# A change to a kernel

A Trainium2 kernel in raw Bass. Each change is traced through the code before it is run; then its result is given, and at the end why.

## The inputs

From the reference program:

~~~python
D_MODEL = 1024
BATCH = 1
SEQ = 512
DEPTH = 2
DEC_BATCH = 8
DEC_SEQ = 1
PAST_LEN = 1024
PAGE_SIZE = 128
N_HEADS = 16
QK_NOPE = 64
QK_ROPE = 32
V_HEAD = 64
Q_LORA = 384
KV_LORA = 256
ROPE_THETA = 10000.0
ATTN_SCALE = (QK_NOPE + QK_ROPE) ** -0.5
Q_BLOCK = 128
POOL_WINDOWS = (2, 4, 8, 16)
N_POOL_GROUPS = len(POOL_WINDOWS)
POOL_GROUP_WIDTH = D_MODEL // N_POOL_GROUPS
POOL_CTX = max(POOL_WINDOWS) - 1
N_EXPERTS = 16
N_EXPERT_GROUPS = 4
EXPERTS_PER_GROUP = N_EXPERTS // N_EXPERT_GROUPS
TOP_K = 2
D_EXPERT = 512
N_MIXERS = 2
N_MLA_LAYERS = (DEPTH + 1) // 2
N_POOL_LAYERS = DEPTH // 2
ALPHA = (2 * DEPTH) ** 0.25
BETA = (8 * DEPTH) ** -0.25
LN_EPS = 1e-5
RMS_EPS = 1e-6
kernel_name = 'mla_pool_hybrid_shared_router_moe_deepnorm_step'
~~~

The reference program's inputs, by name, type and shape:

~~~text
x_prompt: float32 [1, 512, 1024]
x_sample: float32 [8, 1, 1024]
cache_ckv: float32 [1, 80, 128, 256]
cache_krope: float32 [1, 80, 128, 32]
state_pool: float32 [1, 8, 15, 1024]
page_table: int32 [8, 8]
w_dq: float32 [1, 1024, 384]
g_q: float32 [1, 384]
w_uq: float32 [1, 384, 1536]
w_dkv: float32 [1, 1024, 288]
g_kv: float32 [1, 256]
w_uk: float32 [1, 256, 16, 64]
w_uv: float32 [1, 256, 16, 64]
w_o: float32 [1, 1024, 1024]
w_pool: float32 [1, 4, 256, 256]
pool_scale: float32 [1, 1024]
w_router: float32 [1024, 16]
router_bias: float32 [16]
w_gate: float32 [2, 16, 1024, 512]
w_up: float32 [2, 16, 1024, 512]
w_down: float32 [2, 16, 512, 1024]
ln1_g: float32 [2, 1024]
ln1_b: float32 [2, 1024]
ln2_g: float32 [2, 1024]
ln2_b: float32 [2, 1024]
~~~

## The kernel

This version passes the check below. Parts that the changes do not touch are left out, as marked.

~~~python
from contextlib import ExitStack
import numpy as np
import concourse.bass as bass
from concourse import mybir
D = 1024
SEQ = 512
DB = 8
TOK = SEQ + DB
P = 128
NT = SEQ // P + 1
KD = D // P
H, NOPE, ROPE, VH = 16, 64, 32, 64
PAIRS = H // 2
QL, KVL = 384, 256
MQ, MKV = QL // P, KVL // P
HQ = NOPE + ROPE
PAGE, NPAGES, NPHYS = 128, 8, 80
PAST = PAGE * NPAGES
# ... lines 19 to 36 left out
AXX = mybir.AxisListType.X
def rows_of(i):
    return P if i < NT - 1 else DB
def constants():
# ... lines 41 to 51 left out
    put("ident", np.eye(P))
# ... lines 53 to 62 left out
    def natural(t):
        out = np.zeros((P, NT, half), np.float32)
        for j in range(NT):
            out[:rows_of(j), j] = t[P * j:P * j + rows_of(j)]
# ... lines 67 to 70 left out
    put("own_sample", np.broadcast_to(np.where(np.eye(DB) > 0, 0.0, BIG)[None], (H, DB, DB)))
# ... lines 72 to 102 left out
def build(nc, t, consts_shape, place):
    ctx = ExitStack()
    with ctx:
# ... lines 106 to 110 left out
        X = sb("X", [P, NT, D])
        gb = sb("gb", [P, 4, D])
# ... lines 113 to 117 left out
        PS = ctx.enter_context(nc.psum_tensor("PS", [P, 4096], F32))
        def view(buf, off, *dims):
            n = int(np.prod(dims))
            ap = buf[:, off:off + n]
# ... lines 122 to 126 left out
        def const(name):
            off, dims = place[name]
            if len(dims) == 3:
                n = int(np.prod(dims))
                return C[:, off:off + n].rearrange("p (a b c) -> p a b c", a=dims[0], b=dims[1])
            return view(C, off, *dims)
        def bank(b, *dims, off=0):
            return view(PS, 512 * b + off, *(dims or (512,)))
        ident, ones, before = const("ident"), const("ones"), const("before")
# ... lines 136 to 139 left out
        before_e, earlier, prefer = const("before_e"), const("earlier"), const("prefer")
# ... lines 141 to 162 left out
        wuk = view(R1, 8280, MKV, P)
# ... lines 164 to 168 left out
        kpT = view(R1, 9216, 3, PAST)
# ... lines 170 to 176 left out
        qlat = view(arena, 9216, MKV, DB, H)
        olat = view(arena, 9472, MKV, DB, H)
        ps_s = view(arena, 9728, PAST + DB)
        psT_s = view(arena, 10760, NPAGES + 1, H)
        wuv = view(arena, 11328, MKV, D)
        cq = view(arena, 13376, MQ, TOK)
        qs = view(arena, 7000, PAIRS, 16)
        qr = view(arena, 14936, DB, H)
# ... lines 185 to 221 left out
        mv = view(small, 126, NT, 2)
        std, rstd, nmr = view(small, 136, NT), view(small, 141, NT), view(small, 146, NT)
        ca, cb = view(small, 152, NT), view(small, 158, NT)
        qb = [view(arena, 10904 + 48 * s, 3, H) for s in range(3)]
        onat = view(arena, 13376, KVL)
# ... lines 227 to 239 left out
        gb_ld = [[sem(f"gb{w + 1}_ld_{L}") for w in range(2)] for L in range(2)]
# ... lines 241 to 249 left out
        kraw_zero, kv_ps, kv_ss, kv_std, kv_ready, kr_ready, ck_ps, ck_ev = (
            sem(n) for n in ("kraw_zero", "kv_ps", "kv_ss", "kv_std", "kv_ready", "kr_ready",
# ... lines 252 to 259 left out
        ql_ps, qb_set, tp_ps, sc_ps, new_masked, smin_set, sexp_set, sinv_set = (
            sem(n) for n in ("ql_ps", "qb_set", "tp_ps", "sc_ps", "new_masked", "smin_set",
                             "sexp_set", "sinv_set"))
        tp_ev = [sem("tp_ev_dve"), sem("tp_ev_act")]
        spT_ps, spT_ev, pv_ps, onat_set, ol_ps, ol_ev, uv_ps, uv_ev = (
            sem(n) for n in ("spT_ps", "spT_ev", "pv_ps", "onat_set", "ol_ps", "ol_ev", "uv_ps", "uv_ev"))
        mix_ps = sem("mix_ps")
        ln_z, ln_agg, ln_std, ln_rstd, ln_nrm, ln_gam, ln_out = (
            [sem(f"{n}_{L}") for L in range(2)]
            for n in ("ln_z", "ln_agg", "ln_std", "ln_rstd", "ln_nrm", "ln_gam", "ln_out"))
# ... lines 270 to 275 left out
            two = ("wg_ld", "wu_ld", "wd_ld", "xe_ld", "y_st", "gate_ps", "up_ps", "down_ps")
            one = ("xeT_set", "sg_set", "h_set", "y_set")
            return {n: [sem(f"{n}{s}_{L}") for s in range(2)] for n in two} | {n: sem(f"{n}_{L}") for n in one}
        S = [expert_sems(0), expert_sems(1)]
        block = ctx.enter_context(nc.Block())
# ... lines 281 to 286 stand in the diff
            return min(4 - i, 4) if i > 1 else 4
        def hold(eng, s, value):
            eng.wait_ge(s, value)
            if not isinstance(value, int):
                eng.sem_inc(passed, 1)
        @block.sync
        def _(sp):
            sp.dma_start(C[:, 0:P], t["consts"][:, 0:P]).then_inc(x_ld[0], 16)
            for i in range(4):
                sp.dma_start(X[:, i, :], t["x_prompt"][0, P * i:P * (i + 1), :]).then_inc(x_ld[i], 16)
            sp.dma_start(X[0:DB, 4, :], t["x_sample"][:, 0, :]).then_inc(x_ld[4], 16)
# ... lines 298 to 304 left out
            def load_pair(j):
                sp.dma_start(wqn, t["w_uq"][0].rearrange("(m p) n -> p m n", p=P)[:, :, bass.ds(2 * HQ * j, 2 * HQ)]
                             ).then_inc(wqn_ld, 16)
                sp.dma_start(wuk, t["w_uk"][0].rearrange("(m p) h d -> p m (h d)", p=P)[:, :, bass.ds(P * j, P)]
# ... lines 309 to 313 left out
            sp.dma_start(gb[:, 0, :], bcast(t["ln1_g"][0])).then_inc(gb_ld[0][0], 16)
            sp.dma_start(gb[:, 1, :], bcast(t["ln1_b"][0])).then_inc(gb_ld[0][0], 16)
            sp.dma_start(gb[:, 2, :], bcast(t["ln2_g"][0])).then_inc(gb_ld[0][1], 16)
            sp.dma_start(gb[:, 3, :], bcast(t["ln2_b"][0])).then_inc(gb_ld[0][1], 16)
            sp.dma_start(wo, t["w_o"][0].rearrange("(k p) n -> p k n", p=P)).then_inc(wo_ld, 16)
            sp.wait_ge(kv_ready, NT)
            sp.wait_ge(kr_ready, 1)
# ... lines 321 to 329 left out
            def load_pages(b, s):
                for n in range(NPAGES):
                    page = sp.value_load(page_ids[0:1, bass.ds(b * NPAGES + n, 1)], min_val=0, max_val=NPHYS - 1)
                    sp.dma_start(ckp[s][:, n, :], t["cache_ckv"][0, bass.ds(page, 1), :, :].rearrange("a p d -> (a p) d")
# ... lines 334 to 339 left out
            with sp.Fori(2, PAIRS) as j:
# ... lines 341 to 343 left out
                sp.dma_start(xs[bass.ds(ZSTEP * CAP * (j - 2), ZSTEP * CAP), :].rearrange("(a p) d -> p a d", p=CAP),
# ... lines 345 to 353 left out
            def load_expert(L, e, s, gate_free=None, up_free=None, down_free=None):
# ... lines 355 to 357 left out
                sp.dma_start(wg[s], t["w_gate"][L, bass.ds(e, 1), :, :].rearrange("a (p k) f -> p (a k) f", p=P)
# ... lines 359 to 361 left out
                sp.dma_start(wu[s], t["w_up"][L, bass.ds(e, 1), :, :].rearrange("a (p k) f -> p (a k) f", p=P)
# ... lines 363 to 365 left out
                sp.dma_start(wd[s], t["w_down"][L, bass.ds(e, 1), :, :].rearrange("a (k p) d -> p (a k) d", p=P)
                             ).then_inc(q["wd_ld"][s], 16)
            for L in range(2):
# ... lines 369 to 372 left out
                else:
# ... lines 374 to 378 left out
                    sp.wait_ge(ln_out[0], 2 * NT)
                    sp.dma_start(t["o_pool_p"][0, 0, :, :], X[P - CTX:P, 3, :]).then_inc(pool_out, 16)
                    sp.dma_start(t["o_pool_s"][0, :, CTX - 1, :], X[0:DB, 4, :]).then_inc(pool_out, 16)
# ... lines 382 to 384 left out
                with sp.Fori(1, nh) as u:
                    for s in range(2):
                        ex = sp.value_load(tile_ids[0:1, bass.ds(2 * u + s, 1)], min_val=0, max_val=E - 1)
                        load_expert(L, ex, 1 - s, (q["gate_ps"][s], u), (q["up_ps"][s], 2 * u), (q["down_ps"][s], u))
            for i in range(4):
                sp.wait_ge(ln_out[1], NT + i + 1)
                sp.dma_start(t["o_y_p"][0, P * i:P * (i + 1), :], X[:, i, :]).then_inc(out_st, 16)
            sp.wait_ge(ln_out[1], 2 * NT)
            sp.dma_start(t["o_y_s"][:, 0, :], X[0:DB, 4, :]).then_inc(out_st, 16)
# ... lines 394 to 396 left out
        def _(pe):
# ... lines 398 to 404 left out
            def transpose_x(i, g, b):
                n = rows_of(i)
                for kk in range(4):
                    last = nc.tensor.transpose(bank(b, 4, P)[:, kk, 0:n], X[0:n, i, P * (4 * g + kk):P * (4 * g + kk + 1)],
                                               ident[0:n, 0:n])
# ... lines 410 to 439 left out
            for i in range(NT):
                n = rows_of(i)
# ... lines 442 to 449 left out
            for i in range(NT):
                n = rows_of(i)
                if i == 0:
                    pe.wait_ge(kv_ready, NT)
                    pe.wait_ge(kr_ready, 2)
# ... lines 455 to 457 left out
                for c in range(MKV):
                    nc.tensor.transpose(out[:, c, 0:n], ckv[0:n, i, P * c:P * (c + 1)], ident[0:n, 0:n])
                nc.tensor.transpose(out[:, 2, 0:n], kdup[0:n, i, :, :].rearrange("p a b -> p (a b)"), ident[0:n, 0:n]
# ... lines 461 to 466 left out
            def q_even(j, first):
                pe.wait_ge(wq_even, j + 1)
                if not first:
                    pe.wait_ge(act_ev, 3 if isinstance(j, int) and j == 1 else 4 * j - 2)
# ... lines 471 to 474 left out
            def v_both(j):
                pe.wait_ge(q_ev, 4 * j + 1)
                for i in range(4):
                    for c in range(MKV):
                        last = nc.tensor.matmul(bank(4, 4, P)[:, i, :], ckT[:, c, P * i:P * (i + 1)],
                                                wuv[:, c, bass.ds(P * j, P)], start=(c == 0), stop=(c == MKV - 1))
# ... lines 481 to 487 left out
            def k_both(j):
                pe.wait_ge(q_ev, 4 * j + 3)
                pe.wait_ge(wuk_ld, 16 * (j + 1))
                for c in range(MKV):
                    last = nc.tensor.matmul(bank(7), wuk[:, c, :], ckT[:, c, 0:SEQ], start=(c == 0), stop=(c == MKV - 1))
                last.then_inc(for_act, 1)
                pe.wait_ge(q_ev, 4 * j + 4)
                for c in range(MKV):
                    last = nc.tensor.transpose(bank(4, MKV, P)[:, c, :], wuk[:, c, :], ident)
# ... lines 497 to 501 left out
            def attend(p, par, meanwhile):
                def turned(i):
                    hold(pe, exp_set, 8 * p + 4 * par + 4 - i)
                    for k in range(i + 1):
                        last = nc.tensor.transpose(bank(5 + i % 2, 4, P)[:, k, :], prob[:, i, P * k:P * (k + 1)], ident)
                    last.then_inc(t_ps, 1)
                def weighed(i):
                    hold(pe, pt_ev[i % 2], 4 * p + 2 * par + (3 - i) // 2 + 1)
                    for k in range(i + 1):
                        last = nc.tensor.matmul(bank(3, 4, VH, off=256 * par)[:, i, :], probT[:, i % 2, P * k:P * (k + 1)],
                                                V[:, k, bass.ds(P * p + VH * par, VH)], start=(k == 0), stop=(k == i))
# ... lines 513 to 525 left out
            def turn_heads(p):
                pe.wait_ge(o_ev, 2 * p + 2)
                for i in range(4):
                    last = nc.tensor.transpose(bank(7, 4, P)[:, i, :], osb[:, i, :], ident)
# ... lines 530 to 537 left out
                    q_even(p + 1, False)
                attend(p, 0, v_both if more else None)
                scores(1)
                if more:
                    q_odd(p + 1, False)
                attend(p, 1, k_both if more else None)
# ... lines 544 to 555 stand in the diff
            pair(PAIRS - 1, True, False)
            turn_heads(PAIRS - 1)
            def latent_q():
                pe.wait_ge(ln_z[0], 4)
                for j in range(PAIRS):
                    for c in range(MKV):
                        last = nc.tensor.matmul(bank(3, MKV, PAIRS, 16)[:, c, j, :], wukT[:, j, P * c:P * (c + 1)], qs[:, j, :],
                                                start=True, stop=True)
                last.then_inc(ql_ps, 1)
            def turn_pages(b, s, use):
                pe.wait_ge(page_ld[s], 16 * NPAGES * use)
                n = 0
                for c in range(3):
# ... lines 569 to 587 stand in the diff
                pe.wait_ge(tp_ev[1], 3 * b + 3)
                pe.wait_ge(qb_set, b + 1)
                for hf in range(2):
                    for c in range(3):
                        nc.tensor.matmul(bank(hf)[0:H, :], qb[s][:, c, :], kpT[:, c, 512 * hf:512 * (hf + 1)],
                                         start=(c == 0), stop=(c == 2))
                for c in range(3):
                    last = nc.tensor.matmul(bank(2, DB)[0:H, :], qb[s][:, c, :], ckT[:, c, SEQ:TOK], start=(c == 0), stop=(c == 2))
# ... lines 596 to 602 left out
                hold(pe, sexp_set, b + 1)
                turned = bank(6, NPAGES + 1, H, off=256)
                for n in range(NPAGES):
                    nc.tensor.transpose(turned[:, n, :], ps_s[0:H, P * n:P * (n + 1)], ident[0:H, 0:H])
                nc.tensor.transpose(turned[0:DB, NPAGES, :], ps_s[0:H, PAST:PAST + DB], ident[0:H, 0:H]).then_inc(spT_ps, 1)
                if after_one:
                    pe.wait_ge(ol_ev, b)
            def weigh_pages(b, s):
                pe.wait_ge(spT_ev, b + 1)
                for n in range(NPAGES):
                    nc.tensor.matmul(bank(7, KVL)[0:H, :], psT_s[:, n, :], ckp[s][:, n, :], start=(n == 0), stop=False)
                nc.tensor.matmul(bank(7, KVL)[0:H, :], psT_s[0:DB, NPAGES, :], ckv[0:DB, 4, :], start=False, stop=True
                                 ).then_inc(pv_ps, 1)
            def samples():
# ... lines 617 to 623 left out
                pe.wait_ge(ol_ev, DB)
                for j in range(PAIRS):
                    for c in range(MKV):
                        last = nc.tensor.matmul(bank(3, PAIRS, DB, 2, off=256)[:, j, :, :], wuv[:, c, P * j:P * (j + 1)],
                                                olat[:, c, :, 2 * j:2 * j + 2], start=(c == 0), stop=(c == MKV - 1))
                last.then_inc(uv_ps, 1)
            def mix(L, i):
                n, b0 = rows_of(i), 2 * (i % 2)
# ... lines 632 to 645 left out
            def pool(i):
                pe.wait_ge(ln_out[0], NT + i + 1)
                if i < 4:
                    for g in range(2):
                        b = turn()
                        for c in range(4):
                            k = 4 * g + c
                            out = bank(b, 4, P)[:, c, :]
                            last = nc.tensor.matmul(out, X[:, i, P * k:P * (k + 1)], band[:, min(i, 1), k // 2, 0:P],
                                                    start=True, stop=(i == 0))
                            if i:
                                last = nc.tensor.matmul(out[:, 0:CTX], X[:, i - 1, P * k:P * (k + 1)], band[:, 1, k // 2, P:BAND],
                                                        start=False, stop=True)
                        last.then_inc(turn_ps, 1)
                else:
                    b = turn()
                    pe.wait_ge(st_ld, 32)
                    for k in range(KD):
# ... lines 664 to 666 left out
                        last = nc.tensor.matmul(out, X[0:DB, 4, P * k:P * (k + 1)], own_s[0:DB, k // 2, :],
                                                start=False, stop=True)
                    last.then_inc(turn_ps, 1)
            def router(L, i):
                n = rows_of(i)
                pe.wait_ge(ln_out[L], i + 1)
# ... lines 673 to 682 left out
            def counts(L):
                pe.wait_ge(sel_set, L + 1)
                nc.tensor.matmul(bank(6, NT * E, off=128), before, r_sel, start=True, stop=True)
                last = nc.tensor.matmul(bank(6, NT * E, off=208), ones, r_sel, start=True, stop=True)
# ... lines 687 to 733 left out
            pe.wait_ge(tp_ev[0], 3)
            pe.wait_ge(tp_ev[1], 3)
# ... lines 736 to 762 left out
        def _(pool_e):
# ... lines 764 to 773 left out
            hold(pool_e, wqn_ld, 16)
            copy_even()
            copy_odd()
            with pool_e.Fori(1, PAIRS) as j:
                hold(pool_e, wqn_ld, 16 * (j + 1))
                hold(pool_e, q_ps, 4 * j - 2)
                copy_even()
                hold(pool_e, q_ps, 4 * j)
                copy_odd()
            def load_keys(b, s):
                for n in range(NPAGES):
                    page = pool_e.value_load(page_ids[0:1, bass.ds(b * NPAGES + n, 1)], min_val=0, max_val=NPHYS - 1)
                    pool_e.dma_start(krp[s][:, n, 0, :], t["cache_krope"][0, bass.ds(page, 1), :, :].rearrange("a p d -> (a p) d")
                                     ).then_inc(kr_ld, 16)
# ... lines 788 to 803 stand in the diff
                    load_keys(3 * u + d, d % 3)
            hold(pool_e, pv_ps, DB - 1)
            load_keys(DB - 1, 1)
            hold(pool_e, uv_ps, 1)
# ... lines 808 to 815 stand in the diff
                for i in range(NT):
                    for idx in (idx_a, idx_b):
                        pool_e.indirect_dma_start(
                            xs[:, :], bass.IndirectOffsetOnAxis(ap=idx[0:rows_of(i), i:i + 1], axis=0),
                            X[0:rows_of(i), i, :], None).then_inc(scat, 16)
                hold(pool_e, scat, 160 * (L + 1))
                if L == 0:
                    hold(pool_e, q["xeT_set"], 1)
                    pool_e.dma_start(gb[:, 0, :], bcast(t["ln1_g"][1])).then_inc(gb_ld[1][0], 16)
                    pool_e.dma_start(gb[:, 1, :], bcast(t["ln1_b"][1])).then_inc(gb_ld[1][0], 16)
                hold(pool_e, tab_set, 2 * L + 2)
                nh = pool_e.value_load(n_half[0:1, 0:1], min_val=E // 2, max_val=TILES // 2)
                for s in range(2):
                    hold(pool_e, q["y_st"][s], 16 * nh)
                def gather(i):
                    n, s = rows_of(i), i % 3
                    if i >= 3:
                        hold(pool_e, ln_z[L], NT + i - 2)
                    for idx, y in ((idx_a, ya), (idx_b, yb)):
                        pool_e.indirect_dma_start(y[s][0:n, :], None, yd[:, :],
                                                  bass.IndirectOffsetOnAxis(ap=idx[0:n, i:i + 1], axis=0)).then_inc(gath[s], 16)
                for i in range(3):
                    gather(i)
# ... lines 839 to 845 stand in the diff
                    hold(pool_e, ln_out[0], 2 * NT)
                    pool_e.dma_start(gb[:, 2, :], bcast(t["ln2_g"][1])).then_inc(gb_ld[1][1], 16)
                    pool_e.dma_start(gb[:, 3, :], bcast(t["ln2_b"][1])).then_inc(gb_ld[1][1], 16)
        @block.scalar
        def _(act):
            act.wait_ge(kraw_zero, 1)
            for i in range(NT):
                act.wait_ge(xt_ps, 2 * i + 2)
                nc.scalar.activation(XT[:, 4:8, P * i:P * i + rows_of(i)], bank((2 * i + 1) % 4, 4, P)[:, :, 0:rows_of(i)],
                                     ACT.Copy).then_inc(xt_ev[1], 1)
# ... lines 856 to 860 left out
            for i in range(NT):
                n = rows_of(i)
                raw = bank(4 + i % 2, KVL + ROPE)[0:n, :]
                act.wait_ge(kv_ps, i + 1)
                nc.scalar.activation(kraw[0:n, i, :], raw[:, KVL:], ACT.Copy)
# ... lines 866 to 874 left out
            for i in range(NT):
                n = rows_of(i)
                act.wait_ge(ck_ps, i + 1)
                nc.scalar.activation(ckT[:, :, P * i:P * i + n], bank(6 + i % 2, 3, P)[:, :, 0:n], ACT.Copy).then_inc(ck_ev, 1)
            def take_v(j, n):
                act.wait_ge(for_act, n)
                nc.scalar.activation(V[:, :, bass.ds(P * j, P)], bank(4, 4, P), ACT.Copy).then_inc(act_ev, 1)
            def take_k(j, n):
                act.wait_ge(for_act, n)
                nc.scalar.activation(kT[0][0:64, :], bank(7)[0:64, :], ACT.Copy)
                nc.scalar.activation(kT[1][64:128, :], bank(7)[64:128, :], ACT.Copy).then_inc(act_ev, 1)
                act.wait_ge(for_act, n + 1)
                nc.scalar.activation(wukT[:, bass.ds(j, 1), :], bank(4, 1, KVL), ACT.Copy).then_inc(act_ev, 1)
# ... lines 888 to 893 left out
            def take_probs(p, par, i):
                act.wait_ge(t_ps, 8 * p + 4 * par + 4 - i)
                nc.scalar.activation(probT[:, 1, 0:P * (i + 1)], bank(6, P * (i + 1)), ACT.Copy).then_inc(pt_ev[1], 1)
            def take_heads(p, n):
                act.wait_ge(for_act, n)
                nc.scalar.activation(oT[:, bass.ds(p, 1), 0:SEQ], bank(7, 1, SEQ), ACT.Copy).then_inc(act_ev, 1)
# ... lines 900 to 921 left out
            take_heads(PAIRS - 1, 4 * PAIRS)
            turns = [0]
            def take_turn(dst, src_dims, cols=None):
                n = turns[0]
                turns[0] += 1
# ... lines 927 to 938 stand in the diff
                for g in range(2):
                    take_turn(xr[L][i % 2][:, 4 * g:4 * g + 4, 0:rows_of(i)], (4, P), rows_of(i))
            def experts(L):
                q = S[L]
                def load_rows(s, first):
# ... lines 944 to 955 left out
                for i in range(NT):
                    n = rows_of(i)
                    nc.scalar.activation(X[0:n, i, :], X[0:n, i, :], ACT.Copy, scale=ALPHA).then_inc(xscaled, 1)
                def tile(u, s, stored):
                    tl = 2 * u + s
                    act.wait_ge(q["xeT_set"], tl + 1)
                    load_rows(s, bass.ds(CAP * (tl + 2), CAP))
# ... lines 963 to 967 left out
                    nc.scalar.activation(ys[s][0:CAP, 0:512], bank(4)[0:CAP, :], ACT.Copy).then_inc(q["y_set"], 1)
                    act.wait_ge(q["y_set"], 2 * tl + 4)
                    act.dma_start(yd[bass.ds(CAP * tl, CAP), :], ys[s][0:CAP, :]).then_inc(q["y_st"][s], 16)
                tile(0, 0, False)
                tile(0, 1, False)
                with act.Fori(1, nh) as u:
                    tile(u, 0, True)
                    tile(u, 1, True)
# ... lines 976 to 985 stand in the diff
                                     bias=s_mneg[0:H, :], accum_out=s_sum[0:H, :]).then_inc(sexp_set, 1)
                if more:
                    take_pages(b + 1)
                if after_one:
                    take_latent_out(b - 1)
            def samples():
                sample(0, False, True)
                with act.Fori(1, DB - 1) as b:
# ... lines 994 to 1013 stand in the diff
                        for g in range(2):
                            take_turn(poolT[:, 4 * g:4 * g + 4, P * i:P * (i + 1)], (4, P))
# ... lines 1016 to 1029 stand in the diff
            def link(ins):
                chain[0] += 1
                ins.then_inc(dve_step, 1)
                dve.wait_ge(dve_step, chain[0])
            v = nc.vector
            v.memset(kraw[:, 4, :], 0.0).then_inc(kraw_zero, 1)
            v.memset(qs, 0.0)
            link(v.memset(qr, 0.0))
            for i in range(NT):
                dve.wait_ge(xt_ps, 2 * i + 1)
                v.tensor_copy(XT[:, 0:4, P * i:P * i + rows_of(i)], bank((2 * i) % 4, 4, P)[:, :, 0:rows_of(i)]).then_inc(xt_ev[0], 1)
# ... lines 1041 to 1045 left out
            for i in range(NT):
                n = rows_of(i)
                dve.wait_ge(kv_std, i + 1)
                link(v.reciprocal(krs[0:n, i:i + 1], kstd[0:n, i:i + 1]))
                v.scalar_tensor_tensor(out=ckv[0:n, i, :], in0=bank(4 + i % 2, KVL)[0:n, :], scalar=krs[0:n, i:i + 1],
                                       in1=gkv[0:n, :], op0=ALU.mult, op1=ALU.mult).then_inc(kv_ready, 1)
                if i == 1:
                    dve.wait_ge(rq_std, 2)
                    link(v.reciprocal(rq, rq))
                if i >= 1 and i <= MQ:
                    m = i - 1
                    ins = v.scalar_tensor_tensor(out=cq[:, m, :], in0=cq[:, m, :], scalar=gq[:, m:m + 1], in1=rq,
                                                 op0=ALU.mult, op1=ALU.mult)
# ... lines 1059 to 1063 left out
            v.tensor_tensor(tmp[0], x1, cos_k, ALU.mult)
            v.tensor_tensor(tmp[1], x2, sin_k, ALU.mult)
            v.tensor_tensor(tmp[2], x1, sin_k, ALU.mult)
            link(v.tensor_tensor(tmp[3], x2, cos_k, ALU.mult))
            v.tensor_tensor(krot[:, :, 0:half], tmp[0], tmp[1], ALU.subtract)
            v.tensor_tensor(krot[:, :, half:ROPE], tmp[2], tmp[3], ALU.add).then_inc(kr_ready, 1)
            dve.wait_ge(kr_ready, 1)
            v.tensor_copy(kdup, krot.unsqueeze(2).to_broadcast([P, NT, 4, ROPE])).then_inc(kr_ready, 1)
            dve.wait_ge(ck_ev, 4)
            v.tensor_copy(kT[0][64:128, :], ckT[64:128, 2, 0:SEQ])
            v.tensor_copy(kT[1][0:64, :], ckT[0:64, 2, 0:SEQ]).then_inc(kr_ready, 1)
            def take_q(j, parity, hf, n):
# ... lines 1076 to 1079 left out
                ins = v.tensor_tensor(qT[parity][:, HALF * hf:HALF * (hf + 1)], ps, tab, ALU.mult)
                if hf:
                    lo, hi = (slice(0, 64), slice(64, 128)) if parity == 0 else (slice(64, 128), slice(0, 64))
                    c = slice(HALF - DB, HALF)
                    v.tensor_tensor(qs[lo, bass.ds(j, 1), DB * parity:DB * (parity + 1)], ps[lo, c].unsqueeze(1),
                                    tab[lo, c].unsqueeze(1), ALU.mult)
                    ins = v.tensor_tensor(qr[hi, :, bass.ds(2 * j + parity, 1)], ps[hi, c].unsqueeze(2),
                                          tab[hi, c].unsqueeze(2), ALU.mult)
                ins.then_inc(q_ev, 1)
            def mins(p, par):
                for i in (3, 2, 1, 0):
                    hold(dve, s_ps, 8 * p + 4 * par + scored(i))
                    w = P * (i + 1)
                    sc = score(i)
                    v.tensor_tensor_reduce(sc, sc, causal[:, SEQ - w:SEQ], 1.0, BIG, ALU.add, ALU.min,
# ... lines 1095 to 1099 left out
            def head_out(p, par):
                dve.wait_ge(exp_set, 8 * p + 4 * par + 4)
                v.reciprocal(rinv[:, 4 * par:4 * par + 4], rsum[:, 4 * par:4 * par + 4]).then_inc(rinv_set, 1)
                dve.wait_ge(rinv_set, 2 * p + par + 1)
                dve.wait_ge(o_ps, 2 * p + par + 1)
                v.tensor_tensor(osb[:, :, VH * par:VH * (par + 1)], bank(3, 4, VH, off=256 * par),
                                rinv[:, 4 * par:4 * par + 4].unsqueeze(2).to_broadcast([P, 4, VH]), ALU.mult).then_inc(o_ev, 1)
# ... lines 1107 to 1118 left out
                pair(p, True)
            pair(PAIRS - 1, False)
            def set_qb(b, s):
                v.tensor_copy(qb[s][:, 0:MKV, :].unsqueeze(2), qlat[:, :, bass.ds(b, 1), :])
                v.tensor_copy(qb[s][:, MKV:MKV + 1, :], qr[:, bass.ds(b, 1), :]).then_inc(qb_set, 1)
# ... lines 1124 to 1130 stand in the diff
            def sample(b, after_one, more_in):
                if more_in is not None:
                    set_qb(b + 1, more_in)
                dve.wait_ge(sc_ps, b + 1)
                v.tensor_tensor(bank(2, 1, DB)[0:H, :, :], bank(2, 1, DB)[0:H, :, :], own_sample[0:H, bass.ds(b, 1), :], ALU.add
                                ).then_inc(new_masked, 1)
                dve.wait_ge(new_masked, b + 1)
                v.tensor_reduce(s_mneg[0:H, :], view(PS, 0, PAST + DB)[0:H, :], AXX, ALU.min).then_inc(smin_set, 1)
# ... lines 1139 to 1143 left out
                turned = bank(6, NPAGES + 1, H, off=256)
# ... lines 1145 to 1147 left out
                v.reciprocal(s_inv[0:H, :], s_sum[0:H, :]).then_inc(sinv_set, 1)
                dve.wait_ge(sinv_set, b + 1)
            def samples():
                dve.wait_ge(ql_ps, 1)
                for c in range(MKV):
                    ins = v.tensor_copy(qlat[:, c, :, :].rearrange("p b (j e) -> p j e b", e=2),
                                        bank(3, MKV, PAIRS, 16)[:, c, :, :].rearrange("p j (e b) -> p j e b", e=2))
# ... lines 1155 to 1165 left out
                for e in range(2):
                    part = slice(64 * e, 64 * e + 64)
                    ins = v.tensor_copy(oT[part, :, SEQ:TOK].unsqueeze(3), bank(3, PAIRS, DB, 2, off=256)[part, :, :, e:e + 1])
                ins.then_inc(uv_ev, 1)
            def stats(L, which, i):
                n = rows_of(i)
                k = NT * which + i + 1
                x = X[0:n, i, :]
                if which == 0:
                    dve.wait_ge(mix_ps, NT * L + i + 1)
                    v.scalar_tensor_tensor(out=x, in0=x, scalar=ALPHA, in1=view(PS, 1024 * (i % 2), D)[0:n, :],
                                           op0=ALU.mult, op1=ALU.add).then_inc(ln_z[L], 1)
                else:
                    s = i % 3
                    dve.wait_ge(gath[s], 32 * ((L if s == 2 else 2 * L) + i // 3 + 1))
                    dve.wait_ge(xscaled, NT * L + i + 1)
                    link(v.scalar_tensor_tensor(out=x, in0=ya[s][0:n, :], scalar=ca[0:n, i:i + 1], in1=x,
                                                op0=ALU.mult, op1=ALU.add))
                    v.scalar_tensor_tensor(out=x, in0=yb[s][0:n, :], scalar=cb[0:n, i:i + 1], in1=x,
                                           op0=ALU.mult, op1=ALU.add).then_inc(ln_z[L], 1)
                dve.wait_ge(ln_z[L], k)
                for c in range(2):
# ... lines 1188 to 1209 stand in the diff
                def by_group(a):
                    return a.rearrange("p (a b) -> p a b", b=EPG)
                over = [P, NT, E]
                dve.wait_ge(lg_exp, L + 1)
                link(v.tensor_scalar_add(r_exp, r_exp, 1.0))
                link(v.reciprocal(r_s, r_exp))
                if L == 0:
                    dve.wait_ge(router_ld, 32)
                link(v.tensor_tensor(five(r_bias), five(r_s), bias_row.unsqueeze(1).to_broadcast(over), ALU.add))
                b4 = by_group(r_bias)
                sums = r_big[:, 0:120].rearrange("p (a b) -> p a b", b=6)
                v.tensor_tensor(sums[:, :, 0:3], b4[:, :, 0:3], b4[:, :, 1:4], ALU.add)
                v.tensor_tensor(sums[:, :, 3:5], b4[:, :, 0:2], b4[:, :, 2:4], ALU.add)
                link(v.tensor_tensor(sums[:, :, 5:6], b4[:, :, 0:1], b4[:, :, 3:4], ALU.add))
# ... lines 1224 to 1227 left out
                link(v.tensor_tensor(gp, gp, prefer.unsqueeze(1).to_broadcast([P, NT, GROUPS]), ALU.mult))
# ... lines 1229 to 1234 left out
                link(v.tensor_tensor(cmp, cmp, earlier.unsqueeze(1).to_broadcast(wide), ALU.mult))
                link(v.tensor_reduce(by_group(r_rank), cmp, AXX, ALU.add))
                link(v.tensor_tensor(cmp, bi, bj, ALU.is_gt))
                link(v.tensor_reduce(by_group(r_comb), cmp, AXX, ALU.add))
                link(v.tensor_tensor(r_rank, r_rank, r_comb, ALU.add))
                link(v.scalar_tensor_tensor(out=by_group(r_sel), in0=by_group(r_rank), scalar=float(2),
                                            in1=r_gsel.unsqueeze(2).to_broadcast([P, NT * GROUPS, EPG]),
                                            op0=ALU.is_lt, op1=ALU.mult))
                link(v.tensor_tensor(r_comb, r_s, r_sel, ALU.mult))
                link(v.tensor_reduce(r_den, five(r_comb), AXX, ALU.add))
                link(v.reciprocal(r_den, r_den))
                link(v.tensor_tensor(five(r_comb), five(r_comb), r_den.unsqueeze(2).to_broadcast(over), ALU.mult))
                v.tensor_scalar(r_sel[:, 64:80], r_sel[:, 64:80], real_row, None, ALU.mult).then_inc(sel_set, 1)
                dve.wait_ge(cnt_ps, L + 1)
                cum, in_tile, sofar = five(r_rank), bank(6, NT, E, off=208), five(r_bias)
                link(v.tensor_copy(sofar[:, 1, :], in_tile[:, 0, :]))
                for j in range(1, NT - 1):
                    link(v.tensor_tensor(sofar[:, j + 1, :], sofar[:, j, :], in_tile[:, j, :], ALU.add))
                link(v.tensor_tensor(r_nt, sofar[:, NT - 1, :], in_tile[:, NT - 1, :], ALU.add))
                v.tensor_tensor(cum[:, 1:NT, :], sofar[:, 1:NT, :], bank(6, NT, E, off=128)[:, 1:NT, :], ALU.add)
                link(v.tensor_copy(cum[:, 0, :], bank(6, NT, E, off=128)[:, 0, :]))
# ... lines 1256 to 1258 left out
                link(v.tensor_reduce(r_ex, k5, AXX, ALU.add))
                tri = r_big[:, 0:E * E].rearrange("p (a b) -> p a b", a=E)
                link(v.tensor_tensor(tri, r_ex.unsqueeze(1).to_broadcast([P, E, E]), before_e, ALU.mult))
                link(v.tensor_reduce(r_ovb, tri, AXX, ALU.add))
                link(v.scalar_tensor_tensor(out=r_diff, in0=r_ovb, scalar=float(CAP), in1=slot_over, op0=ALU.mult, op1=ALU.add))
                link(v.tensor_scalar(five(r_slot), cum, float(CAP), None, ALU.is_ge))
                link(v.tensor_tensor(five(r_slot), five(r_slot), r_diff.unsqueeze(1).to_broadcast(over), ALU.mult))
                link(v.tensor_tensor(five(r_slot), five(r_slot), cum, ALU.add))
                link(v.tensor_tensor(five(r_slot), five(r_slot), slot0.unsqueeze(1).to_broadcast(over), ALU.add))
                link(v.scalar_tensor_tensor(out=r_slot, in0=r_slot, scalar=1.0, in1=r_sel, op0=ALU.add, op1=ALU.mult))
                v.tensor_reduce(r_all, five(r_slot), AXX, ALU.add)
                link(v.tensor_reduce(r_a, five(r_slot), AXX, ALU.max))
                v.tensor_scalar(idx_a, r_a, -1.0, None, ALU.add).then_inc(idx_set, 1)
                link(v.tensor_tensor(r_b, r_all, r_a, ALU.subtract))
                v.tensor_scalar(idx_b, r_b, -1.0, None, ALU.add).then_inc(idx_set, 1)
                link(v.tensor_tensor(five(r_bias), five(r_slot), r_a.unsqueeze(2).to_broadcast(over), ALU.is_equal))
                link(v.tensor_tensor(r_bias, r_bias, r_comb, ALU.mult))
                v.tensor_reduce(ca, five(r_bias), AXX, ALU.add)
                link(v.tensor_tensor(r_comb, r_comb, r_bias, ALU.subtract))
                v.tensor_reduce(cb, five(r_comb), AXX, ALU.add)
                one = slice(0, 1)
                v.tensor_copy(r_tab[one, 0:E], expert[one, :])
                link(v.tensor_tensor(r_end[one, :], r_ovb[one, :], r_ex[one, :], ALU.add))
# ... lines 1282 to 1286 left out
                link(v.tensor_tensor(ke, ke, ks, ALU.mult))
                link(v.tensor_tensor(ke, ke, expert[one, :].unsqueeze(1).to_broadcast([1, NOV, E]), ALU.mult))
                link(v.tensor_reduce(r_tab[one, E:TILES], ke, AXX, ALU.add))
                v.tensor_copy(tile_ids[one, 0:TILES], r_tab[one, 0:TILES]).then_inc(tab_set, 1)
                link(v.tensor_reduce(r_nov[one, :], r_ex[one, :], AXX, ALU.add))
                link(v.tensor_scalar(r_nh[one, 0:NOV // 2], even_k[one, :], r_nov[one, :], None, ALU.is_lt))
                link(v.tensor_reduce(r_nov[one, :], r_nh[one, 0:NOV // 2], AXX, ALU.add))
                v.tensor_scalar(n_half[one, :], r_nov[one, :], float(E // 2), None, ALU.add).then_inc(tab_set, 1)
            def experts(L):
# ... lines 1296 to 1305 left out
                def tile(u, s, stored):
# ... lines 1307 to 1311 left out
                    v.tensor_tensor(h[s][:, 0:KF - 1, :], sg[s][:, 0:KF - 1, :], bank(2 + s, KF, CAP)[:, 0:KF - 1, :], ALU.mult
                                    ).then_inc(q["h_set"], 1)
                    dve.wait_ge(q["up_ps"][s], 2 * u + 2)
                    v.tensor_tensor(h[s][:, KF - 1, :], sg[s][:, KF - 1, :], bank(6 + s, CAP), ALU.mult).then_inc(q["h_set"], 1)
# ... lines 1316 to 1319 left out
                tile(0, 0, False)
                tile(0, 1, False)
                with dve.Fori(1, nh) as u:
                    tile(u, 0, True)
                    tile(u, 1, True)
# ... lines 1325 to 1333 stand in the diff
            dve.wait_ge(wp_ld, 16)
            dve.wait_ge(st_ld, 32)
# ... lines 1336 to 1362 stand in the diff
_OUTS = [("o_y_p", (1, SEQ, D)), ("o_y_s", (DB, 1, D)), ("o_ckv_p", (1, 1, SEQ, KVL)), ("o_kr_p", (1, 1, SEQ, ROPE)),
         ("o_pool_p", (1, 1, CTX, D)), ("o_ckv_s", (1, DB, 1, KVL)), ("o_kr_s", (1, DB, 1, ROPE)),
         ("o_pool_s", (1, DB, CTX, D))]
def kernel(**inputs):
    import concourse.bacc as _bacc
# ... lines 1368 to 1380 left out
~~~

## The check

Each version is built for the chip and then run in the instruction-level simulator with its race detector on. The run must end, and the outputs must be finite and agree with the reference within bounds. A version can fail by a data race, a semaphore race, a deadlock, NaN or inf, wrong values, a read of memory that it has not written, or a refusal by the build. The simulator fills memory that was never written with NaN and refuses most reads of bytes that still belong to an earlier tile.

## Change 1, to the kernel above

~~~diff
--- before.py
+++ after.py
@@ -281,6 +281,7 @@
         def bcast(row, n=P):
             return row.unsqueeze(0).to_broadcast([n] + list(row.shape))
         turn_bank = [4, 5, 7]
+        page_bank = [4, 5, 3]
         def score(i):
             return bank((2, 2, 1, 0)[i], P * (i + 1), off=256 if i == 0 else 0)
         def scored(i):
@@ -544,12 +545,12 @@
             pe.wait_ge(cq_done, 1)
             pe.wait_ge(ck_ev, NT)
             pe.wait_ge(wuv_ld, 16)
-            pe.wait_ge(kr_ready, 3)
             q_even(0, True)
             v_both(0)
             q_odd(0, True)
             k_both(0)
             pe.wait_ge(q_ev, 4)
+            pe.wait_ge(kr_ready, 3)
             pair(0, False, True)
             with pe.Fori(1, PAIRS - 1) as p:
                 pair(p, True, True)
@@ -569,19 +570,21 @@
                     if c == MKV:
                         pe.wait_ge(kr_dup, b + 1)
                     for hf in range(2):
-                        if not isinstance(b, int) or b > 0 or n >= 2:
-                            pe.wait_ge(tp_ev[n % 2], 3 * b + n // 2)
+                        if n >= 3:
+                            pe.wait_ge(tp_ev[(n - 3) % 2], 3 * b + (n - 3) // 2 + 1)
+                        elif n == 2 and isinstance(b, int) and b == 0:
+                            pe.wait_ge(qb_set, 1)
                         for a in range(4):
                             pg = 4 * hf + a
                             src = (ckp[s][:, pg, P * c:P * (c + 1)] if c < MKV
                                    else krp[s][:, pg, :, :].rearrange("p a b -> p (a b)"))
-                            last = nc.tensor.transpose(bank(4 + n % 2, 4, P)[:, a, :], src, ident)
+                            last = nc.tensor.transpose(bank(page_bank[n % 3], 4, P)[:, a, :], src, ident)
                         last.then_inc(tp_ps, 1)
                         n += 1
             def turn_latent_out(b):
                 hold(pe, onat_set, b + 1)
                 for c in range(MKV):
-                    last = nc.tensor.transpose(bank(3, MKV, H)[:, c, :], onat[0:H, P * c:P * (c + 1)], ident[0:H, 0:H])
+                    last = nc.tensor.transpose(bank(7, MKV, H, off=256)[:, c, :], onat[0:H, P * c:P * (c + 1)], ident[0:H, 0:H])
                 last.then_inc(ol_ps, 1)
             def sample(b, s, before, after_one, following):
                 pe.wait_ge(tp_ev[0], 3 * b + 3)
@@ -788,16 +791,14 @@
                 hold(pool_e, kr_ld, 16 * NPAGES * (b + 1))
                 nc.gpsimd.tensor_copy(krp[s][:, :, 1:4, :], krp[s][:, :, 0:1, :].to_broadcast([P, NPAGES, 3, ROPE])
                                       ).then_inc(kr_dup, 1)
-            def shift(L, which, i):
+            def shift(L, i):
                 n = rows_of(i)
                 if i == 0:
-                    hold(pool_e, gb_ld[L][which], 32)
-                hold(pool_e, ln_gam[L], NT * which + i + 1)
-                nc.gpsimd.tensor_tensor(X[0:n, i, :], X[0:n, i, :], gb[0:n, 2 * which + 1, :], ALU.add).then_inc(ln_out[L], 1)
+                    hold(pool_e, gb_ld[L][1], 32)
+                hold(pool_e, ln_gam[L], i + 1)
+                nc.gpsimd.tensor_tensor(X[0:n, i, :], X[0:n, i, :], gb[0:n, 3, :], ALU.add).then_inc(ln_out[L], 1)
             hold(pool_e, pt_ld, 16)
             load_keys(0, 0)
-            for i in range(4):
-                shift(0, 0, i)
             with pool_e.Fori(0, (DB - 2) // 3) as u:
                 for d in (1, 2, 3):
                     hold(pool_e, pv_ps, 3 * u + d)
@@ -808,8 +809,6 @@
             pool_e.dma_start(wpool, t["w_pool"][0].rearrange("g (k p) d -> p (g k) d", p=P)).then_inc(wp_ld, 16)
             for L in range(2):
                 q = S[L]
-                for i in ((4,) if L == 0 else range(NT)):
-                    shift(L, 0, i)
                 hold(pool_e, idx_set, 2 * (L + 1))
                 hold(pool_e, zero_st, 16 * (PAIRS - 1))
                 hold(pool_e, ln_out[L], NT)
@@ -839,7 +838,7 @@
                 hold(pool_e, q["xe_ld"][1], 64 * (nh + 1))
                 gather(3)
                 for i in range(NT):
-                    shift(L, 1, i)
+                    shift(L, i)
                     if i == 0:
                         gather(4)
                 if L == 0:
@@ -927,12 +926,14 @@
                 act.wait_ge(turn_ps, n + 1)
                 src = bank(turn_bank[n % 3], *src_dims)
                 nc.scalar.activation(dst, src if cols is None else src[:, :, 0:cols], ACT.Copy).then_inc(turn_ev, 1)
-            def normalise(L, which, i):
+            def deviation(L, which, i):
                 n = rows_of(i)
-                k = NT * which + i + 1
-                act.wait_ge(ln_agg[L], k)
+                act.wait_ge(ln_agg[L], NT * which + i + 1)
                 nc.scalar.activation(std[0:n, i:i + 1], mv[0:n, i, 1:2], ACT.Sqrt, bias=ln_eps[0:n, :]).then_inc(ln_std[L], 1)
-                act.wait_ge(ln_rstd[L], k)
+            def normalise(L, i):
+                n = rows_of(i)
+                deviation(L, 1, i)
+                act.wait_ge(ln_rstd[L], i + 1)
                 nc.scalar.activation(X[0:n, i, :], X[0:n, i, :], ACT.Identity, scale=rstd[0:n, i:i + 1],
                                      bias=nmr[0:n, i:i + 1]).then_inc(ln_nrm[L], 1)
             def take_rows(L, i):
@@ -976,10 +977,10 @@
             def take_pages(b):
                 for n in (1, 3, 5):
                     act.wait_ge(tp_ps, 6 * b + n + 1)
-                    nc.scalar.activation(kpT[:, n // 2, 512:1024], bank(5), ACT.Copy).then_inc(tp_ev[1], 1)
+                    nc.scalar.activation(kpT[:, n // 2, 512:1024], bank(page_bank[n % 3]), ACT.Copy).then_inc(tp_ev[1], 1)
             def take_latent_out(b):
                 act.wait_ge(ol_ps, b + 1)
-                nc.scalar.activation(olat[:, :, bass.ds(b, 1), :], bank(3, MKV, 1, H), ACT.Copy).then_inc(ol_ev, 1)
+                nc.scalar.activation(olat[:, :, bass.ds(b, 1), :], bank(7, MKV, 1, H, off=256), ACT.Copy).then_inc(ol_ev, 1)
             def sample(b, after_one, more):
                 act.wait_ge(smin_set, b + 1)
                 nc.scalar.activation(ps_s[0:H, :], view(PS, 0, PAST + DB)[0:H, :], ACT.Exp, scale=-1.0,
@@ -994,20 +995,20 @@
                     sample(b, True, True)
                 sample(DB - 1, True, False)
                 take_latent_out(DB - 1)
-            normalise(0, 0, 0)
+            deviation(0, 0, 0)
             for i in range(1, 4):
                 take_rows(0, i - 1)
-                normalise(0, 0, i)
+                deviation(0, 0, i)
             act.wait_ge(zero_st, 16 * (PAIRS - 1))
             take_pages(0)
             take_rows(0, 3)
             samples()
-            normalise(0, 0, 4)
+            deviation(0, 0, 4)
             take_rows(0, 4)
             experts(0)
             for step in range(2 * NT + 1):
                 if step < NT:
-                    normalise(0, 1, step)
+                    normalise(0, step)
                 if 2 <= step < NT + 2:
                     i = step - 2
                     if i < 4:
@@ -1016,14 +1017,14 @@
                     else:
                         take_turn(poolT[:, :, SEQ:TOK], (KD, DB))
                 if 4 <= step < NT + 4:
-                    normalise(1, 0, step - 4)
+                    deviation(1, 0, step - 4)
                 if step == 6:
                     act.wait_ge(ln_z[0], 2 * NT)
                 if step >= 6:
                     take_rows(1, step - 6)
             experts(1)
             for i in range(NT):
-                normalise(1, 1, i)
+                normalise(1, i)
         @block.vector
         def _(dve):
             chain = [0]
@@ -1124,7 +1125,7 @@
             def take_pages(b):
                 for n in (0, 2, 4):
                     dve.wait_ge(tp_ps, 6 * b + n + 1)
-                    v.tensor_copy(kpT[:, n // 2, 0:512], bank(4)).then_inc(tp_ev[0], 1)
+                    v.tensor_copy(kpT[:, n // 2, 0:512], bank(page_bank[n % 3])).then_inc(tp_ev[0], 1)
             def latent_out(b):
                 dve.wait_ge(pv_ps, b + 3)
                 v.tensor_scalar(onat[0:H, :], bank(7, KVL)[0:H, :], s_inv[0:H, :], None, ALU.mult).then_inc(onat_set, 1)
@@ -1188,22 +1189,29 @@
                     ins = v.bn_stats(bn[0:n, i, 6 * c:6 * c + 6], X[0:n, i, 512 * c:512 * (c + 1)])
                 link(ins)
                 v.bn_aggr(mv[0:n, i, :], bn[0:n, i, :]).then_inc(ln_agg[L], 1)
-            def spread(L, which, i):
+            def norm1(L, i):
                 n = rows_of(i)
-                k = NT * which + i + 1
-                dve.wait_ge(ln_std[L], k)
+                x, gains, offsets = X[0:n, i, :], gb[0:n, 0, :], gb[0:n, 1, :]
+                stats(L, 0, i)
+                if i == 0:
+                    dve.wait_ge(gb_ld[L][0], 32)
+                dve.wait_ge(ln_agg[L], i + 1)
+                link(v.scalar_tensor_tensor(out=x, in0=x, scalar=mv[0:n, i, 0:1], in1=gains, op0=ALU.subtract, op1=ALU.mult))
+                dve.wait_ge(ln_std[L], i + 1)
+                link(v.reciprocal(rstd[0:n, i:i + 1], std[0:n, i:i + 1]))
+                v.scalar_tensor_tensor(out=x, in0=x, scalar=rstd[0:n, i:i + 1], in1=offsets, op0=ALU.mult, op1=ALU.add
+                                       ).then_inc(ln_out[L], 1)
+            def spread(L, i):
+                n = rows_of(i)
+                dve.wait_ge(ln_std[L], NT + i + 1)
                 link(v.reciprocal(rstd[0:n, i:i + 1], std[0:n, i:i + 1]))
                 v.tensor_scalar(nmr[0:n, i:i + 1], mv[0:n, i, 0:1], rstd[0:n, i:i + 1], -1.0, ALU.mult, ALU.mult).then_inc(ln_rstd[L], 1)
-            def gain(L, which, i):
+            def gain(L, i):
                 n = rows_of(i)
-                dve.wait_ge(ln_nrm[L], NT * which + i + 1)
+                dve.wait_ge(ln_nrm[L], i + 1)
                 if i == 0:
-                    dve.wait_ge(gb_ld[L][which], 32)
-                v.tensor_tensor(X[0:n, i, :], X[0:n, i, :], gb[0:n, 2 * which, :], ALU.mult).then_inc(ln_gam[L], 1)
-            def norm(L, which, i):
-                stats(L, which, i)
-                spread(L, which, i)
-                gain(L, which, i)
+                    dve.wait_ge(gb_ld[L][1], 32)
+                v.tensor_tensor(X[0:n, i, :], X[0:n, i, :], gb[0:n, 2, :], ALU.mult).then_inc(ln_gam[L], 1)
             def route(L):
                 def five(a):
                     return a.rearrange("p (a b) -> p a b", a=NT)
@@ -1325,9 +1333,9 @@
             dve.wait_ge(act_ev, 4 * PAIRS)
             v.memset(bank(6, NT * E), 0.0).then_inc(lg_zero, 1)
             for i in range(4):
-                norm(0, 0, i)
+                norm1(0, i)
             samples()
-            norm(0, 0, 4)
+            norm1(0, 4)
             route(0)
             experts(0)
             v.memset(bank(6, NT * E), 0.0).then_inc(lg_zero, 1)
@@ -1336,27 +1344,28 @@
             wp4 = wpool.rearrange("p (g k) d -> p g k d", g=4)
             v.tensor_tensor(wp4, wp4, pscale.rearrange("p (g d) -> p g d", g=4).unsqueeze(2).to_broadcast([P, 4, 2, 256]),
                             ALU.mult).then_inc(wp_ready, 1)
-            for step in range(NT + 5):
-                for L, which, i in ((0, 1, step), (1, 0, step - 4)):
-                    if i == 3 and L == 1:
+            for step in range(NT + 4):
+                if step < NT:
+                    stats(0, 1, step)
+                if 2 <= step <= NT:
+                    gain(0, step - 1)
+                if step < NT:
+                    spread(0, step)
+                if step == 0:
+                    gain(0, 0)
+                if step >= 4:
+                    if step - 4 == 3:
                         dve.wait_ge(pool_out, 32)
-                    if 0 <= i < NT:
-                        stats(L, which, i)
-                    if (1 if L else 2) <= i <= NT:
-                        gain(L, which, i - 1)
-                    if 0 <= i < NT:
-                        spread(L, which, i)
-                    if L == 0 and i == 0:
-                        gain(L, which, i)
+                    norm1(1, step - 4)
             route(1)
             experts(1)
             for i in range(NT + 1):
                 if i < NT:
                     stats(1, 1, i)
                 if i:
-                    gain(1, 1, i - 1)
+                    gain(1, i - 1)
                 if i < NT:
-                    spread(1, 1, i)
+                    spread(1, i)
 _INS = ["x_prompt", "x_sample", "cache_ckv", "cache_krope", "state_pool", "page_table", "w_dq", "g_q", "w_uq", "w_dkv",
         "g_kv", "w_uk", "w_uv", "w_o", "w_pool", "pool_scale", "w_router", "router_bias", "w_gate", "w_up", "w_down",
         "ln1_g", "ln1_b", "ln2_g", "ln2_b"]
~~~

### Trace

1. Hunks in order.
 - `page_bank = [4, 5, 3]` is added.
 - PE's `kr_ready, 3` wait moves below `k_both(0)`.
 - `turn_pages` rotates PSUM banks 4, 5, 3 with new `tp_ev` waits and a `qb_set` wait.
 - `turn_latent_out` moves from bank 3 to bank 7, columns 256 to 287.
 - GpSimd's `shift` keeps only the second norm, so its eight first-norm calls for L=0 and L=1 shrink to none.
 - ScalarE's `normalise` splits into `deviation` and `normalise(L, i)`; `take_pages` and `take_latent_out` follow the new banks.
 - VectorE gains `norm1`; `spread` and `gain` lose `which`; the step loop is rewritten with 9 trips.
 Correction: the first-norm calls removed are 4+1 for L=0 and 5 for L=1, ten in all.

2. The `kr_ready` move. The third increment marks `kT[0][64:128]` and `kT[1][0:64]`. Do `q_even`, `v_both` or `k_both` read kT? The printed parts use wuk, ckT and wuv. Further, `v_both(0)` waits `q_ev` 1, whose producer `take_q` is queued on VectorE behind the kT copies. The first kT readers, the scores in `pair(0, ...)`, come after the moved wait. Banks 6 and 7 are covered by `ck_ev, NT`, and banks 4 and 5 by `kv_ready, NT` and ScalarE's queue order before `ck_ev`. Closed.

3. Page rotation inside one sample. Banks for n=0..5 are 4,5,3,4,5,3. VectorE empties n=0,2,4 and ScalarE n=1,3,5.
 - n=3 waits `tp_ev[0] >= 3b+1`: n=0 emptied from bank 4.
 - n=4 waits `tp_ev[1] >= 3b+1`: n=1 emptied from bank 5.
 - n=5 waits `tp_ev[0] >= 3b+2`: n=2 emptied from bank 3.
 For b=3 these are 10, 10 and 11. The evacuators read `bank(page_bank[n % 3])`, the same bank. Right.

4. Rotation between samples. For b > 0, n=0,1,2 have no wait. Of the page turns, the last to fill their banks were n=3,4,5 of b-1. `sample(b-1)` opens with `tp_ev[0]` and `tp_ev[1]` at 3(b-1)+3 = 3b, so all six are empty. The call of `turn_pages(b)` is in left-out lines. Yet evacuating it overwrites the single kpT, which `sample(b-1)` reads with its score matmuls after those waits. A correct program therefore needs the call after them. For b=7 the level is 21, reached by 7 samples of 3. Closed as far as printed.

5. Bank 3 at b=0. Its earlier user is `latent_q`, read by VectorE's qlat copies. PE waits `qb_set, 1` before n=2. `set_qb(0)` reads qlat, so its increment follows those reads in VectorE's strict FIFO. Before that, mix(0,3) used banks 2 and 3; `latent_q` waits `ln_z[0], 4`, after VectorE's read.
 Could this wait deadlock? It needs `latent_q` ahead of `turn_pages(0)` on PE, and `set_qb(0)` ahead of `take_pages(0)`'s n=2 on VectorE. `samples()` begins with `ql_ps` and the qlat copies. The exact order of the next calls is in left-out lines 1155 to 1165 and 687 to 762. No printed line gives the wrong order. It stays a possible hang, not a shown one.

6. Bank 7 sharing. `weigh_pages(b)` writes columns 0 to 255 on H rows and VectorE reads them in `latent_out`. `turn_latent_out(b)` holds `onat_set >= b+1`, after that read, so PE and VectorE do not meet. ScalarE reads columns 256 to 287; the next writer of bank 7 is `weigh_pages(b+1)`. `sample(b+1)` ends with `pe.wait_ge(ol_ev, b+1)`, after ScalarE's read. Middle trip b=4: `ol_ev >= 4` before weighing 4. The accumulation group of `weigh_pages` is issued unbroken, so the transposes' bit clearing, which the Trainium skill's PSUM page describes for the whole bank, cannot cut it. Index end is 256+32=288 of 512. Afterwards bank 3 takes the `uv` matmuls: its last pages were emptied by the waits at 24 in `sample(7)`. A later turn into bank 7 follows `ol_ev, DB`. Closed.

7. `norm1` arithmetic and hazards. It computes x=(x-mean)·gain, then x·rstd+offset, equal to the old formula. `stats` links bn_stats; `ln_agg` covers mv; the first product and the reciprocal are linked. The Trainium skill's VectorE page warns that its drain does not make a scalar operand readable by the next instruction, and every such read here follows a wait. All SBUF inputs start at partition 0. ScalarE and VectorE both only read mv.

8. Counts. `ln_std` and `ln_agg` receive 10 per L; `norm1` waits i+1 and `spread` NT+i+1. `ln_rstd`, `ln_nrm` and `ln_gam` receive 5, all waited at i+1. `ln_out` gets 5 from VectorE and 5 from GpSimd. Can the two mix? GpSimd holds `ln_out[L], NT` before scattering, and its shifts follow it, so increments 6 to 10 are ordered after 1 to 5. Waits at NT+i+1 keep their meaning.

9. gb rows. `norm1` reads gb rows 0 and 1 after `gb_ld[L][0], 32` at i=0. GpSimd reloads them for layer 1 after `hold(pool_e, ln_out[L], NT)`, hence after `norm1(0, 4)`. Rows 2 and 3 reload after `ln_out[0], 2 * NT`. Safe.

10. VectorE step loop, NT=5. Step 0: stats 0, spread 0, gain 0. Step 1: stats 1, spread 1. Steps 2 to 4: stats s, gain s-1, spread s. Step 4 ends with norm1(1,0). Step 5: gain 4, norm1(1,1). Step 8: norm1(1,4). All gains occur once. norm1(1,0) needs ScalarE's deviation(1,0,0) at its step 4, behind poolT(2), which needs shift 2 and gain 2 from VectorE step 3: available. ScalarE step 5 needs gain 3, step 6 gain 4, both issued before the norm1 that waits on those steps. `pool_out, 32` still precedes row tile 3. rstd and mv reuse at norm1(1,i) follows gain(0,i)'s `ln_nrm` wait; std reuse follows ScalarE's `ln_agg` wait. No cycle.

11. First pass. norm1(0,i) waits deviation(0,0,i); ScalarE reaches it after take_rows(0,i-1), which needs `ln_out[0] >= i`, now raised by norm1(0,i-1). No cycle.

12. Removed GpSimd waits. The four shifts also held GpSimd until `ln_gam` 4 before load_keys(1). Now `pv_ps` alone stands before it. `latent_out(b)` waiting b+3 implies two earlier increments in left-out lines, and the placement of krp[1] and krp[2] is left out too. An early key load over live attention bytes is therefore an open question that no printed line proves. load_keys(0, 0) already ran before the shifts.

13. Weighing. Banks, counts, gb reuse and both norm schedules close. The open risks, ranked, are the krp ordering in step 12 (a race) and the hidden call order around `qb_set` in step 5 (a hang). The riskiest new access is bank 7's columns 256 to 287, closed by `pe.wait_ge(ol_ev, b)`. The forecast is a pass.

Verdict before the run: it passes the check (chance of passing: 77 in 100).

### Result

The version passed the check.

## Why change 1 passed

A near version failed with a data race:

~~~text
PsumBankConflict: PSUM bank conflict (core 0): Activation READ(PS) and the earlier PE WRITE(PS) both use PSUM bank 3, partitions 0-31, and nothing orders them: the earlier instruction is PE instruction #1011 and engine Activation is only synchronized with PE instructions through #1009.
Prior Instruction I-2014 :  PE Matmult out=[dt.float32@PS_set+1552:[[4096, 128], [1, 16]]] in=[dt.float32@C_set:[[3715, 16], [1, 16]], dt.float32@arena_set+13504:[[15152, 16], [1, 128]]] start_tensor_calc=True stop_tensor_calc=True is_transpose=True tile_size=(32, 128) tile_position=(0, 0)  update:S[ol_ps]++1
[cut]
~~~

From that version to this one:

~~~diff
--- before.py
+++ after.py
@@ -585,5 +585,5 @@
                 hold(pe, onat_set, b + 1)
                 for c in range(MKV):
-                    last = nc.tensor.transpose(bank(3, MKV, H)[:, c, :], onat[0:H, P * c:P * (c + 1)], ident[0:H, 0:H])
+                    last = nc.tensor.transpose(bank(7, MKV, H, off=256)[:, c, :], onat[0:H, P * c:P * (c + 1)], ident[0:H, 0:H])
                 last.then_inc(ol_ps, 1)
             def sample(b, s, before, after_one, following):
@@ -981,5 +981,5 @@
             def take_latent_out(b):
                 act.wait_ge(ol_ps, b + 1)
-                nc.scalar.activation(olat[:, :, bass.ds(b, 1), :], bank(3, MKV, 1, H), ACT.Copy).then_inc(ol_ev, 1)
+                nc.scalar.activation(olat[:, :, bass.ds(b, 1), :], bank(7, MKV, 1, H, off=256), ACT.Copy).then_inc(ol_ev, 1)
             def sample(b, after_one, more):
                 act.wait_ge(smin_set, b + 1)
~~~

The riskiest point is bank 3. The change gives it to pages n=2 and n=5 through `page_bank = [4, 5, 3]`. ScalarE empties n=5 after only its `tp_ps` wait.

In the near version `turn_latent_out` also wrote `bank(3, MKV, H)`. Its `hold(pe, onat_set, b + 1)` waits for VectorE, not for ScalarE's `tp_ev[1]`. PE could therefore transpose latent outputs into bank 3 while ScalarE still read a page there.

The message names the PE transpose that updates `ol_ps`: offset 1552 is 3·512+16, the second chunk. It says Activation is synchronized only through #1009, while the write is #1011. It cuts off the reading instruction. The n=5 page copy is the likely one, since `take_latent_out` waits on `ol_ps` itself.

The passing version writes and reads `bank(7, MKV, H, off=256)` instead. There `onat_set` puts VectorE's read of columns 0 to 255 first, and `pe.wait_ge(ol_ev, b)` puts ScalarE's read before the next `weigh_pages`.

The rule is in the message and on the Trainium skill's PSUM page: two engines may not be in one bank and quadrant unordered, even at different columns.

The trace in hindsight. Step 6 decided it: it orders VectorE's and ScalarE's bank 7 reads against PE. Steps 3 and 4 order the page writes. None names the conflict that moving latent outputs off bank 3 avoids.

Step 1's "eight" first-norm calls should be ten (4+1+5), as its own correction says; The recounts 10, 10, 11 in step 3 and 288 in step 6 hold.

Steps 4 and 5 rest on left-out call order, step 12 on left-out `krp` placement and `pv_ps` increments. The pass shows no hang and no reported race in those places in the simulator; a chip was not run.

To carry over. When a PSUM bank joins a rotation, list every other user of that bank and check that each one's write waits for the rotation's last reader, not only for its own input.
